# Two transformer blocks over 256 tokens with attention, convolution and feed-forward

A Trainium2 kernel in raw Bass, and a series of changes to it. Each change is traced through the code, then its result is given.

The kernel records one instruction list per engine in `prog` and emits the five lists in a block at the end; `op` and `dma` return (semaphore, count) tokens (`op` returns `None` when `inc` is false), and `waits_of` turns the tokens given to a later instruction into waits, dropping those that the engine has already waited for. Weights stream through `W32` in units that `pump` loads on the `sp` queue, and are held as high and low float32r parts in `WH` and `WL`. SBUF buffers sit at fixed offsets, so many names share bytes at different times and tokens decide when a reuse is allowed. Activations live in `X` (two 128-token rows, `tb` 0 and 1, of 1024 columns), are normalised into `S1`, turned on the Tensor engine and split into `AH` and `AL` for the matmuls. Between the two blocks `between_norms` applies a gain held in `g1b` and two normalisations, and the last loop scales each row by `g2b` and stores it to `out`.

## The inputs

The reference program's inputs, by name, type and shape:

~~~text
x: float32 [1, 256, 1024]
c: float32 [1, 1024]
ctx: float32 [1, 256, 1024]
c_ctx: float32 [1024]
w_ada: float32 [1, 1024, 6144]
b_ada: float32 [1, 6144]
norm1_g: float32 [1, 1024]
norm2_g: float32 [1, 1024]
w_in: float32 [1, 1024, 2560]
dw_kernel: float32 [1, 31, 512]
dw_bias: float32 [1, 512]
conv_ln_g: float32 [1, 512]
conv_ln_b: float32 [1, 512]
rpb: float32 [1, 8, 15, 31]
w_out: float32 [1, 1024, 1024]
w_mlp1: float32 [1, 1024, 4096]
w_mlp2: float32 [1, 4096, 1024]
final_g: float32 [1024]
norm_mix_2: float32 [1, 1024]
w_in_2: float32 [1, 1024, 4808]
w_up_a_2: float32 [1, 512, 1024]
w_up_b_2: float32 [1, 512, 1024]
w_out_2: float32 [1, 1024, 1024]
norm_ffn_2: float32 [1, 1024]
w_gate_2: float32 [1, 1024, 2816]
w_up_2: float32 [1, 1024, 2816]
w_down_2: float32 [1, 2816, 1024]
norm_final_2: float32 [1024]
~~~

## The kernel

This version passes the check below. Parts that the changes do not touch are left out, as marked.

~~~python
import numpy as np
import concourse.bass as bass
from concourse import mybir
from contextlib import ExitStack
F32 = mybir.dt.float32
F32R = mybir.dt.float32r
ALU = mybir.AluOpType
ACT = mybir.ActivationFunctionType
AX = mybir.AxisListType
D = 1024
T = 256
NH = 8
EPS = 1e-6
NEG = -1e30
SENT = -3e38
IDX_SCALE = (64 ** -0.5) * (8 ** -0.5)
FF2 = 2816
KB = 1024
RW = 4
RH = 4
AHEAD = 3
AHEAD_ADA = 1
AHEAD_FIRST = 3
UB = 8 * KB
def build_program(nc, d, out):
    ctx = ExitStack()
    with ctx:
        base = 16512
        def at(name, off_kb, shape, dt=F32):
            return nc.alloc_sbuf_tensor_at(name, shape, dt, offset=base + int(off_kb * KB))
        W32 = [at(f"W32_{i}", 8 * i, [128, 2048]) for i in range(RW)]
        WH = [at(f"WH_{i}", 32 + 8 * i, [128, 2048], F32R) for i in range(RH)]
        WL = [at(f"WL_{i}", 64 + 8 * i, [128, 2048], F32R) for i in range(RH)]
        X = at("X", 96, [128, 2, D])
        o = 104
        g1b = at("g1b", o, [128, D])
        g2b = at("g2b", o + 4, [128, D])
        lnC = at("lnC", o + 8, [128, 384])
        caus = at("caus", o + 9.5, [128, 384])
# ... lines 40 to 56 left out
        def M(name, off, shape, dt=F32):
            return at(name, m0 + off, shape, dt)
        S1 = M("S1", 0, [128, 2, D])
        S2 = M("S2", 8, [128, 2048])
        AH = M("AH", 16, [128, 8, 256], F32R)
        AL = M("AL", 24, [128, 8, 256], F32R)
        CH = M("CH", 32, [128, 8, 256], F32R)
        CL = M("CL", 40, [128, 8, 256], F32R)
        rows1 = [M(f"rows1_{i}", 32 + 2 * i, [4, 512]) for i in range(4)]
        XC = M("XC", 48, [128, 2, D])
        XC2 = M("XC2", 56, [128, 2, D])
        hTc = M("hTc", 0, [128, 8, 256])
        Q = M("Q", 48, [128, 2, 512])
        Kt = M("Kt", 52, [128, 2, 512])
        V = M("V", 56, [128, 2, 512])
        KC = M("KC", 60, [128, 2, 512])
        VC = M("VC", 64, [128, 2, 512])
        U = M("U", 68, [128, 2, 512])
        G = M("G", 72, [128, 2, 512])
        cacc = M("cacc", 72, [128, 4, 256])
        ccen = M("ccen", 68, [128, 4, 256])
        hp = M("hp", 76, [128, 4, 288])
        csq = M("csq", 76, [128, 4, 256])
        tmp = M("tmp", 80.5, [128, 512])
        QR = M("QR", 0, [128, 2, 512])
        KR = M("KR", 4, [128, 2, 512])
        qrT = M("qrT", 32, [128, 4, 256])
        qT = M("qT", 36, [128, 4, 256])
        kT = M("kT", 40, [128, 4, 256])
        kcT = M("kcT", 44, [128, 4, 256])
        bias = [M(f"bias{i}", 8 + 2 * i, [128, 2, 256]) for i in range(4)]
        O1 = M("O1", 0, [128, 2, 512])
        rows2 = [M(f"rows2_{i}", 4 + 2 * i, [4, 512]) for i in range(2)]
        P1 = [M(f"P1_{i}", 48 + 2 * i, [128, 512]) for i in range(2)]
        PT1 = [M(f"PT1_{i}", (52, 54, 83)[i], [128, 512]) for i in range(3)]
        s1 = [M(f"s1_{i}", 60 + i, [128, 256]) for i in range(2)]
        crs = M("crs", 62, [128, 256])
        hid = [M(f"hid{i}", 32 + 4 * i, [128, 2, 512]) for i in range(2)]
        HH = [M(f"HH{i}", 40 + 4 * i, [128, 4, 256], F32R) for i in range(2)]
        HL = [M(f"HL{i}", 48 + 4 * i, [128, 4, 256], F32R) for i in range(2)]
        rel = [M(f"rel{i}", 56 + 2 * i, [128, 512]) for i in range(2)]
        raw = [M(f"raw{i}", 32 + 4 * i, [128, 2, 512]) for i in range(2)]
        rr = [M(f"rr{i}", 40 + 4 * i, [128, 2, 512]) for i in range(2)]
        qiT = M("qiT", 48, [128, 4, 256])
        qbT = M("qbT", 52, [128, 4, 256])
        qaT = M("qaT", 56, [128, 4, 256])
        kaT = M("kaT", 60, [128, 4, 256])
        va = M("va", 64, [128, 2, 512])
        kiT = M("kiT", 68, [128, 256])
        kbT = M("kbT", 69, [128, 256])
        small = M("small", 70, [128, 2, 200])
        skk = [M(f"skk{i}", 72 + i, [128, 2, 128]) for i in range(2)]
        Ob = M("Ob", 74, [128, 2, 512])
        mB = M("mB", 78, [128, 384])
        P2 = [M(f"P2_{i}", 1.5 * i, [128, 384]) for i in range(2)]
        PT2 = [M(f"PT2_{i}", (3, 4.5, 83)[i], [128, 384]) for i in range(3)]
        s2 = [M(f"s2_{i}", 6 + 1.5 * i, [128, 384]) for i in range(2)]
        rlu = [M(f"rlu{i}", 9 + 1.5 * i, [128, 384]) for i in range(2)]
        Oa = M("Oa", 12, [128, 2, 512])
        sco = M("sco", 74, [128, 384])
        ga = M("ga", 32, [128, 2, D])
        gb = M("gb", 40, [128, 2, D])
        YH = [M(f"YH{i}", 56 - 8 * i, [128, 4, 256], F32R) for i in range(2)]
        YL = [M(f"YL{i}", 60 - 8 * i, [128, 4, 256], F32R) for i in range(2)]
        ZN = M("ZN", 74, [128, 2, D])
        mrg = M("mrg", 0, [128, 2, D])
        mt = [M(f"mt{i}", 64 + 2 * i, [128, 512]) for i in range(2)]
        bank = [ctx.enter_context(nc.psum_tensor(f"bank{i}", [128, 512], F32)) for i in range(8)]
        bfree = [[] for _ in range(8)]
        prog = {e: [] for e in ("pe", "act", "dve", "pool", "sp")}
        value = {}
        seen = {e: {} for e in prog}
        def waits_of(e, toks):
            need = {}
            todo = list(toks)
            while todo:
                t = todo.pop()
                if t is None:
                    continue
                if isinstance(t, list):
                    todo.extend(t)
                    continue
                need[t[0]] = max(need.get(t[0], 0), t[1])
            outw = []
            for s, v in need.items():
                if seen[e].get(s, 0) < v:
                    seen[e][s] = v
                    outw.append((s, v))
            return outw
        def op(e, fn, *toks, inc=True):
            w = waits_of(e, toks)
            if inc:
                value[e] = value.get(e, 0) + 1
            prog[e].append((w, fn, e if inc else None, 1))
            return (e, value.get(e, 0)) if inc else None
        def dma(e, dst, src, sem, *toks):
            w = waits_of(e, toks)
            value[sem] = value.get(sem, 0) + 16
            prog[e].append((w, lambda q, dst=dst, src=src: q.dma_start(dst, src), sem, 16))
            return (sem, value[sem])
        def pe(fn, *t, inc=True):
            return op("pe", fn, *t, inc=inc)
        def act(fn, *t):
            return op("act", fn, *t)
        def dve(fn, *t):
            return op("dve", fn, *t)
        def mm(o_, l, r, start, stop, *t, inc=False):
            return pe(lambda e: e.matmul(o_, l, r, start=start, stop=stop), *t, inc=inc)
        def copy(e, o_, i_, *t):
            if e == "act":
                return act(lambda q: q.activation(o_, i_, ACT.Copy), *t)
            return dve(lambda q: q.tensor_copy(o_, i_), *t)
        def tt(o_, a, b, alu, *t):
            return dve(lambda q: q.tensor_tensor(o_, a, b, alu), *t)
        def tsc(o_, a, s1_, s2_, a0, a1, *t):
            if a1 is None:
                return dve(lambda q: q.tensor_scalar(o_, a, s1_, None, a0), *t)
            return dve(lambda q: q.tensor_scalar(o_, a, s1_, s2_, a0, a1), *t)
        def stt(o_, a, s, b, a0, a1, *t):
            return dve(lambda q: q.scalar_tensor_tensor(o_, a, s, b, a0, a1), *t)
        units = []
        def add_unit(parts, lo="dve"):
            units.append((parts, lo))
            return len(units) - 1
        def unit_of(w, k0, nk, cols, lo="dve"):
            wid = sum(c[1] for c in cols)
            parts, c0 = [], 0
            for n0, cw in cols:
                src = w[k0 * 128:(k0 + nk) * 128, n0:n0 + cw].rearrange("(k p) n -> p k n", p=128)
                parts.append((c0, cw, src))
                c0 += cw
            return add_unit((nk, wid, parts), lo)
# ... lines 189 to 194 left out
        def w32_view(u):
            nk, wid, _ = units[u][0]
            return W32[u % RW][:, 0:nk * wid].rearrange("p (k n) -> p k n", k=nk)
        def pump(u):
            moved = True
            while moved:
                moved = False
                n = state["l"]
                if n < len(units) and (n < RW or (n - RW) in rel_w32):
                    (nk, wid, parts), _ = units[n]
                    v = w32_view(n)
                    for c0, cw, src in parts:
                        tk = dma("sp", v[:, :, c0:c0 + cw], src, f"w{n % RW}", rel_w32.get(n - RW))
                    unit_dma[n] = tk
                    state["l"] += 1
# ... lines 210 to 254 left out
        def col_units(w, cols, kt=8, lo="dve"):
            return [unit_of(w, k0, 4, cols, lo) for k0 in range(0, kt, 4)]
        def lo_first(u):
            return "pool" if u in (4,9) else "dve"
# ... lines 259 to 303 left out
        def tokmaj(ap):
            return ap.rearrange("(t p) n -> p t n", p=128)
        t_cs = dma("act", cs[:, :], d["cs"], "d_cs")
        pump(-AHEAD - 1)
        t_x = dma("act", X[:, :, :], tokmaj(d["x"]), "d_x")
        t_vec = dma("pool", vec[:, :], d["vec"], "d_vec")
        t_ident = dma("pool", ident[:, :], d["ident"], "d_id")
        bada = d["b_ada"]
        t_ones = op("pool", lambda q: q.memset(ones[:, :], 1.0))
# ... lines 313 to 320 left out
        t_ch = dve(lambda q: q.tensor_copy(csx[:, :, 0:2], csv), t_cs)
        t_csx = [t_ch, tt(csx[:, :, 2:4], csv, csx[:, :, 0:2].bitcast(F32), ALU.subtract, t_ch)]
        comb = vec[0:4, 200:202]
        tq = {"n": 0}
        def tbank():
            b = 6 + tq["n"] % 2
            tq["n"] += 1
            w = bfree[b]
            bfree[b] = []
            return b, w
        def transposes(blocks, *toks):
            b, w = tbank()
            for i, (c, src) in enumerate(blocks):
                dst = bank[b][:, c * 128:c * 128 + 128]
                tk = pe(lambda e, dst=dst, src=src: e.transpose(dst, src, ident[:, :]),
                        w, list(toks), t_ident, inc=(i == len(blocks) - 1))
            return b, tk
# ... lines 338 to 349 left out
        def flat(ap):
            return ap.rearrange("p a b -> p (a b)")
        def split_tb(src, nj, H, L, k0, tb, *toks):
            b, tk = transposes([(i, src[:, tb, i * 128:i * 128 + 128]) for i in range(nj)], *toks)
            pv = bank[b][:, 0:nj * 128].rearrange("p (j n) -> p j n", j=nj)
            hv = H[:, k0:k0 + nj, tb * 128:tb * 128 + 128]
            lv = L[:, k0:k0 + nj, tb * 128:tb * 128 + 128]
            a = act(lambda q: q.activation(hv, pv, ACT.Copy), tk, list(toks))
            c = tt(lv, pv, hv.bitcast(F32), ALU.subtract, a, tk, list(toks))
            bfree[b] = [c]
            return [a, c], tk
        nstat = {"n": 0}
        def col():
            nstat["n"] += 1
            assert nstat["n"] <= 94
            return stat[:, nstat["n"] - 1:nstat["n"]]
        def square(src, junk, *toks):
            c = col()
            return c, act(lambda q: q.activation(junk, src, ACT.Square, scale=1.0 / 32, accum_out=c), *toks)
        def power(src, t):
            c = col()
            return c, op("pool", lambda q: q.tensor_tensor(c, src, stat[:, 94:95], ALU.pow), t, t_eps)
        def rstd(parts):
            c = col()
            s0, t0 = parts[0]
            if len(parts) == 2:
                m = tsc(c, s0, parts[1][0], EPS, ALU.add, ALU.add, t0, parts[1][1])
            else:
                m = tsc(c, s0, EPS, None, ALU.add, None, t0)
            return power(c, m)
        hTv = S2[:, :].rearrange("p (k t) -> p k t", k=8)
        def norm_scale(src, tb, r, rt_, *free):
            return [tsc(S1[:, tb, 0:512], src[:, tb, 0:512], r, None, ALU.mult, None, rt_, list(free)),
                    act(lambda q: q.activation(S1[:, tb, 512:1024], src[:, tb, 512:1024], ACT.Copy, scale=r),
                        rt_, list(free))]
        def norm_turn(tb, tx, H, L, Av, Bv, *free):
            toks = []
            for i in range(2):
                b, tk = transposes([(j, S1[:, tb, (4 * i + j) * 128:(4 * i + j) * 128 + 128]) for j in range(4)], tx[i])
                ts = slice(tb * 128, tb * 128 + 128)
                ks = slice(4 * i, 4 * i + 4)
                sv, hv, lv = hTv[:, ks, ts], H[:, ks, ts], L[:, ks, ts]
                if i == 1:
                    ev = [act(lambda q, j=j: q.activation(
                        hTv[:, 4 + j, ts], bank[b][:, j * 128:j * 128 + 128], ACT.Identity,
                        bias=Bv[:, 4 + j:5 + j] if Bv is not None else 0.0, scale=Av[:, 4 + j:5 + j]), tk, list(free))
                        for j in range(4)]
                    bfree[b] = ev
                else:
                    pv = bank[b][:, :].rearrange("p (j n) -> p j n", j=4)
                    ev = tt(sv, pv, Av[:, ks].unsqueeze(2).to_broadcast([128, 4, 128]), ALU.mult, tk, list(free))
                    bfree[b] = [ev]
                    if Bv is not None:
                        ev = tt(sv, sv, Bv[:, ks].unsqueeze(2).to_broadcast([128, 4, 128]), ALU.add, ev)
                a = copy("act" if i else "dve", hv, sv, ev, list(free))
                c = tt(lv, sv, hv.bitcast(F32), ALU.subtract, a, ev, list(free))
                toks += [[a, c]] * 4
            return toks
        def residual(n, tb, bk, tok, gate, *free):
            xv = X[:, tb, 512 * n:512 * n + 512]
            yv = S1[:, tb, 512 * n:512 * n + 512]
            if gate is None:
                t = tt(xv, bank[bk][:, :], xv, ALU.add, tok, list(free))
                bfree[bk] = [t]
            else:
                t = tt(yv, bank[bk][:, :], gate[:, 512 * n:512 * n + 512], ALU.mult, tok, list(free))
                bfree[bk] = [t]
                t = tt(xv, xv, yv, ALU.add, t)
            return t
        def halves(n):
            return slice(512 * n, 512 * n + 512)
        def pairs(ktoks, k0, n, tb):
            return [ktoks[k][tb] for k in range(k0, k0 + n)]
# ... lines 423 to 450 left out
        def norm_in(src, ready, xh, *free):
            ts = []
            for tb in range(2):
                r, rt_ = rstd([square(src[:, tb, :], xh[:, tb, :], ready, list(free))])
                ts.append(tsc(xh[:, tb, :], src[:, tb, :], r, None, ALU.mult, None, rt_))
            return ts
# ... lines 457 to 486 left out
        def rows_of(n, tk, b, c0, w):
            t = copy("act" if n // 2 else "dve", rows1[n][:, :], bank[4 + n // 2][0:4, :], tk)
            bfree[4 + n // 2] = [t]
            for j in range(4):
                c = c0 + 2 * j
                m = mm(bank[b][:, c:c + 2], rows1[n][:, j * 128:j * 128 + 128], comb, True, True, t, t_vec, w,
                       inc=(j == 3))
            return m
# ... lines 495 to 521 left out
        def first_parts(nm, h):
            u = u_in[nm][h]
            res = []
            for tb in range(2):
                pump(u)
                bk = 2 * (nm == "b") + tb
                res.append(part(u, (AH, AL, 4 * h, tb, bk, (0, 512), h == 0, h == 1, pairs(kx, 4 * h, 4, tb)), tb == 1))
            return res
# ... lines 530 to 555 left out
        def turn_u():
            for j in range(0, 4, 2):
                b, tk = transposes([(2 * i + tb, U[:, tb, (j + i) * 128:(j + i) * 128 + 128])
                                    for i in range(2) for tb in range(2)], tu)
                t = copy("act", hp[:, j:j + 2, 15:271], bank[b][:, :].rearrange("p (j n) -> p j n", j=2), tk)
                bfree[b] = [t]
                t_hp.append(t)
            bg.append(conv())
# ... lines 564 to 576 left out
        def background(n):
            def go():
                for _ in range(n):
                    while bg:
                        try:
                            next(bg[0])
                            break
                        except StopIteration:
                            bg.pop(0)
            return go
# ... lines 587 to 610 left out
        def load_bias(h):
            if h < NH:
                bias_tok[h] = dma("pool", bias[h % 4][:, :, :], tokmaj(d["rpb"][h]), f"d_b{h % 4}", bias_free[h % 4])
# ... lines 614 to 633 left out
        def turn_qk(*what):
            for src, dst, ts in what:
                e_, p_ = to_features(src, 4, dst, ["act", "dve"], ts, turn_free)
                t_qk.append(e_)
                t_pqk.append(p_)
        turn_free = []
        def ctx_done():
            turn_free.append(("pe", value["pe"]))
# ... lines 642 to 685 left out
        def fill(n=1):
            for _ in range(n):
                next(ada, None)
        def conv_norm():
# ... lines 690 to 694 left out
            for c in range(4):
                t.append(stt(ccen[:, c, :], mu[:, 0:256], -1.0 / 512, cacc[:, c, :], ALU.mult, ALU.add, tk, conv_last,
                             tu, t_hp))
            bfree[b] = t
# ... lines 699 to 710 left out
            yield
            t = tt(ccen[:, :, :], ccen[:, :, :], crs[:, :].unsqueeze(1).to_broadcast([128, 4, 256]), ALU.mult, t, tsq)
            tn = [act(lambda q, c=c: q.activation(cacc[:, c, :], ccen[:, c, :], ACT.Silu, bias=v_lnb[:, c:c + 1],
                                                  scale=v_lng[:, c:c + 1]), t) for c in range(4)]
            yield
            ch = act(lambda q: q.activation(flat(AH[:, 4:8, :]), flat(cacc[:, :, :]), ACT.Copy), tn, gdone)
            cl = tt(flat(AL[:, 4:8, :]), flat(cacc[:, :, :]), flat(AH[:, 4:8, :]).bitcast(F32), ALU.subtract, ch, tn, gdone)
            k_conv.extend([[[ch, cl], [ch, cl]]] * 4)
            yield
        k_conv = []
        cn = conv_norm()
        its = [(h, tb) for h in range(NH) for tb in range(2)]
        st = {}
        def scores1(n):
            h, tb = its[n]
            b = n % 2
            r = slice(64 * (h % 2), 64 * (h % 2) + 64)
            w = bfree[b]
            bfree[b] = []
            mm(bank[b][:, 0:256], qrT[r, h // 2, tb * 128:tb * 128 + 128], kT[r, h // 2, :], True, True, w, t_qk)
            st["s", n] = mm(bank[b][:, 256:512], qT[r, h // 2, tb * 128:tb * 128 + 128], kcT[r, h // 2, :],
                            True, True, inc=True)
        pv_tok = {}
        pe_tr = {}
        obank = (2, 3)
        def soft1(n):
            h, tb = its[n]
            b = n % 2
            m1, m2, mg = mneg[:, 2 * n:2 * n + 1], mneg[:, 2 * n + 1:2 * n + 2], rl[:, 16 + n:17 + n]
            a = dve(lambda q: q.reduce_max(m1, bank[b][:, 256:512], AX.X), st["s", n])
            bt = bias[h % 4][:, tb, :]
            a = dve(lambda q: q.tensor_tensor_reduce(out=s1[b][:, :], in0=bank[b][:, 0:256], in1=bt, scale=1.0,
                                                     scalar=m1, op0=ALU.add, op1=ALU.max, accum_out=m2),
                    a, bias_tok[h], t_pqk, st.get(("e", n - 2)))
            bias_free[h % 4] = [a]
            g = tsc(mg, m2, -1.0, None, ALU.mult, None, a)
            e1_ = act(lambda q: q.activation(P1[b][:, 0:256], s1[b][:, :], ACT.Exp, bias=mg,
                                             accum_out=lsum[:, 2 * n:2 * n + 1]), g, t_pqk, pe_tr.get(n - 2))
            e2_ = act(lambda q: q.activation(P1[b][:, 256:512], bank[b][:, 256:512], ACT.Exp, bias=mg,
                                             accum_out=lsum[:, 2 * n + 1:2 * n + 2]), g, pe_tr.get(n - 2))
            bfree[b] = [a, e2_]
            st["e", n] = [e1_, e2_]
        def turn1(n):
            b, tk = transposes([(i, P1[n % 2][:, i * 128:i * 128 + 128]) for i in range(4)], st["e", n])
            pe_tr[n] = tk
            t = copy("act" if n % 2 or n < 12 else "dve", PT1[n % 3][:, :], bank[b][:, :], tk, pv_tok.get(n - 3), t_pqk)
            bfree[b] = [t]
            st["t", n] = t
        def pv1(n):
            h, tb = its[n]
            ob = obank[tb]
            w = [st["t", n], tv_, tvc]
            if h == 0:
                w.append(bfree[ob])
# ... lines 765 to 791 left out
        n16 = lsum[:, 0:32].rearrange("p (n r) -> p n r", r=2)
        t = tt(rl[:, 32:48], n16[:, :, 0], n16[:, :, 1], ALU.add, st["e", 15])
        t_rl = dve(lambda q: q.reciprocal(rl[:, 48:64], rl[:, 32:48]), t)
        rlv = rl[:, 48:64].rearrange("p (h t) -> p h t", t=2)
        def o_out(O_, ob, tb, rv_, *toks):
            t = tt(O_[:, tb, :].rearrange("p (h e) -> p h e", e=64),
                   bank[ob][:, :].rearrange("p (h e) -> p h e", e=64),
                   rv_.unsqueeze(2).to_broadcast([128, 8, 64]), ALU.mult, list(toks))
            bfree[ob] = [t]
            return t
        t_o = [o_out(O1, 2 + tb, tb, rlv[:, :, tb], t_rl, pv_tok[14 + tb], t_pqk) for tb in range(2)]
        t_A2 = stt(A2[:, :], mod2[:, 8:16, 0], 1.0, v_n2, ALU.add, ALU.mult, ada2)
        t_B2 = dve(lambda q: q.tensor_copy(modB[:, 0, :], mod2[:, 0:8, 0]), ada2, kx)
        t_rope2 = dma("pool", rope2[:, :, :, :], d["rope2"], "d_r2", t_mod1)
        t_lnC = dma("pool", lnC[:, :], d["lnC"], "d_lc", t_mod1)
        t_caus = dma("pool", caus[:, :], d["caus"], "d_ca", t_mod1)
        fill(20)
        ready = [[], []]
        sq = [[], []]
        def out_parts(us, tb, ktoks, after):
            for u, n, k0, first, last in us:
                pump(u)
                tok = part(u, (AH, AL, k0, tb, 2 * n + tb, (0, 512), first, last, pairs(ktoks[k0 // 4], 0, 4, tb)), tb == 1)
                if last:
                    after(n, tb, tok)
        def out1(n, tb, tok):
            t = residual(n, tb, 2 * n + tb, tok, g1b, t_x, tx_x, ada2, t_o, kk_out[0])
            ready[tb].append(t)
            sq[tb].append(square(X[:, tb, halves(n)], S1[:, tb, halves(n)], t))
        kk_out = [None, k_conv]
        us_out = [(u_out[0], 0, 4, True, False), (u_out[1], 1, 4, True, False),
                  (u_out[2], 0, 0, False, True), (u_out[3], 1, 0, False, True)]
# ... lines 824 to 826 left out
        out_parts(us_out[2:4], 0, kk_out, out1)
        r_, rt_ = rstd(sq[0])
        wo0 = ("pe", value["pe"])
        tx0 = norm_scale(X, 0, r_, rt_)
        out_parts(us_out[0:2], 1, kk_out, out1)
        kh0 = norm_turn(0, tx0, AH, AL, A2, modB[:, 0, :], t_A2, t_B2, wo0)
        out_parts(us_out[2:4], 1, kk_out, out1)
        wo_pe = ("pe", value["pe"])
        kh = [[kh0[k], None] for k in range(8)]
        tx_h = [tx0]
        r_, rt_ = rstd(sq[1])
        tx_h.append(norm_scale(X, 1, r_, rt_))
        t_fg = dma("pool", g1b[:, :], d["final_g"].to_broadcast([128, D]), "d_fg", ready)
        def turn_late(kt, tx, *args):
            for k, t in enumerate(norm_turn(1, tx, *args)):
                kt[k][1] = t
        hfree = [[wo_pe, t_qk, st["e", 15], pv_tok], [wo_pe]]
        hid_free = [[wo_pe], [wo_pe]]
        hh_free = [[wo_pe], [wo_pe]]
        attn_done = [pv_tok[15], pv_tok[14], p4]
        hh_tok = {}
        def half_chunk(us, kt, tb, bk):
            for i, u in enumerate(us):
                pump(u)
                tok = part(u, (AH, AL, 4 * i, tb, bk, (0, 512), i == 0, i == 1, pairs(kt, 4 * i, 4, tb)), tb == 1)
            return tok
        def up1(c, tb, bk=None):
            bk = 4 + tb if bk is None else bk
            r = half_chunk(u_m1[c], kh, tb, bk)
            rv_ = rel[tb][:, :]
            a = act(lambda q: q.activation(rv_, bank[bk][:, :], ACT.Relu), r, st.get(("sq", tb)), attn_done)
            bfree[bk] = [a]
            s = act(lambda q: q.activation(hid[c % 2][:, tb, :], rv_, ACT.Square), a, hid_free[c % 2], attn_done)
            st["sq", tb] = s
            st["hid", c, tb] = s
        def turn_hid(c, nj, tb):
            tk, p_ = split_tb(hid[c % 2], nj, HH[c % 2], HL[c % 2], 0, tb, st["hid", c, tb], hh_free[c % 2], attn_done)
            hh_tok.setdefault(c, [[None, None] for _ in range(nj)])
            for k in range(nj):
                hh_tok[c][k][tb] = tk
            if tb == 0:
                hid_free[c % 2] = []
            hid_free[c % 2] = hid_free[c % 2] + [p_]
# ... lines 870 to 878 left out
                                   pairs(hh_tok[c], 2 * j, 2, tb)), False)
                    if tb == 1 and n == 1:
                        rel_hl.append(tok)
                r.append(tok)
            if tb == 1:
                hh_free[c % 2] = [tok]
            return r
        def feed_forward(nc_, nj, up, dn, early, late=None):
            up(0, 0)
            early()
            up(1, 0, 0)
            up(0, 1)
            turn_hid(0, nj, 0)
            up(1, 1, 1)
            turn_hid(0, nj, 1)
            for c in range(1, nc_):
                if c > 1:
                    up(c, 0)
                if c == nc_ - 1:
                    down(dn[c - 1], c - 1, 0, False, False)
                    up(c, 1)
                    turn_hid(c, nj, 0)
                    r0 = down(dn[c], c, 0, False, True)
                    turn_hid(c, nj, 1)
                    yield r0, 0
                    down(dn[c - 1], c - 1, 1, False, False)
                    yield down(dn[c], c, 1, False, True, late), 1
                else:
                    if c > 1:
                        up(c, 1)
                    for tb in range(2):
                        down(dn[c - 1], c - 1, tb, c == 1, False)
                    for tb in range(2):
                        turn_hid(c, nj, tb)
        ff = feed_forward(8, 4, up1, u_m2,
                          lambda: turn_late(kh, tx_h[1], AH, AL, A2, modB[:, 0, :], t_A2, t_B2, wo_pe),
                          lambda: between_turn(0))
        r_, _ = next(ff)
        kh_pe = ("pe", value["pe"])
        xr = [[], []]
        k2 = [[None, None] for _ in range(8)]
        tx_2 = []
        def between_turn(tb):
            for k, t in enumerate(norm_turn(tb, tx_2[tb], AH, AL, v_mix, None, kh_pe)):
                k2[k][tb] = t
        zn_free = [attn_done, wo_pe, k_conv]
        def between_norms(tb, r):
            zs = []
            for n in range(2):
                t = residual(n, tb, 2 * n + tb, r[n], g2b, ada2, kh, ready[tb], tx_h)
                junk = rel[tb][:, :]
                s1_ = square(X[:, tb, halves(n)], junk, t, st["sq", tb], [z[1][1] for z in zs])
                zv = ZN[:, tb, halves(n)]
                t = tt(zv, X[:, tb, halves(n)], g1b[:, halves(n)], ALU.mult, t, t_fg, zn_free)
                zs.append((s1_, square(zv, junk, t, s1_[1]), t))
            r1, t1 = rstd([z[0] for z in zs])
            cz, cr, c2 = col(), col(), col()
            tz = tsc(cz, zs[0][1][0], zs[1][1][0], None, ALU.add, None, zs[0][1][1], zs[1][1][1])
            t2 = tsc(cr, cz, r1, r1, ALU.mult, ALU.mult, tz, t1)
            r2, t2 = rstd([(cr, t2)])
            t2 = tsc(c2, r2, r1, None, ALU.mult, None, t2, t1)
            tx_ = norm_scale(ZN, tb, c2, t2, [z[2] for z in zs], [z[1][1] for z in zs])
            tx_2.append(tx_)
            xr[tb] = [tsc(X[:, tb, :], ZN[:, tb, :], r1, None, ALU.mult, None, t1, tx_)]
        between_norms(0, r_)
        r_, _ = next(ff)
        gdone2 = ("pe", value["pe"])
        between_norms(1, r_)
        hfin = [hh_tok[7], hh_tok[6], gdone2]
        rawf = [[hfin], [hfin]]
        rrf = [[hfin], [hfin]]
        cnt = {"n": 0}
        prev = None
        def project(nm, scale, after=None, r=None):
            nonlocal prev
            i = cnt["n"] % 2
            cnt["n"] += 1
            bk = (0, 1) if i else (2, 3)
            if r is None:
                r = chunk(u_in2[nm], [(AH, AL, k2, bk)], after=after)
            else:
                bk = (4, 5)
            ts = []
            for tb in range(2):
                t = tm(bk[tb], raw[i][:, tb, :], "act", scale, r[tb], rawf[i])
                prev = rope(rr[i][:, tb, :], raw[i][:, tb, :], 8, rope2, 32, tb, [t, t_rope2], prev, rrf[i])
                ts.append(prev)
            rawf[i] = ts
            return i, ts
        def small_part(tb):
            for i, u in enumerate(u_in2["s"]):
                pump(u)
                tok = part(u, (AH, AL, 4 * i, tb, 2 + tb, (0, 200), i == 0, i == 1, pairs(k2, 4 * i, 4, tb)), tb == 1)
            return tok
        r_qi = [half_chunk(u_in2["qi"], k2, 0, 4)]
        between_turn(1)
        r = [small_part(0)]
        r_qi.append(half_chunk(u_in2["qi"], k2, 1, 5))
        r.append(small_part(1))
        it_qi = project("qi", 1.0, r=r_qi)
        t_nf = dma("pool", g2b[:, :], d["norm_final"].to_broadcast([128, D]), "d_nf", xr)
        t_sm = []
        for tb in range(2):
            t = act(lambda q, tb=tb: q.activation(small[:, tb, :], bank[2 + tb][:, 0:200], ACT.Copy), r[tb], hfin)
            bfree[2 + tb] = [t]
            t_sm.append(t)
        t_kk = []
        for i, c0 in ((0, 0), (1, 128)):
            for tb in range(2):
# ... lines 988 to 997 left out
        def turn_proj(it, dst, eng=("act", "dve")):
            i, ts = it
            e_, p_ = to_features(rr[i], 4, dst, eng, ts, hfin)
            rrf[i] = p_
            return e_
        t_qi = turn_proj(it_qi, qiT)
        def dots():
            acc = [None, None]
            for h in range(NH):
# ... lines 1007 to 1013 left out
                a = act(lambda q, rv_=rv_, b=b: q.activation(rv_[:, :], bank[b][:, 128:512], ACT.Relu), tk,
                        st.get(("rf", h % 2)), k2)
                bfree[b] = [a]
                yield
                new = []
                for tb in range(2):
                    cc = slice(0, 128) if tb == 0 else slice(128, 384)
                    wv = small[:, tb, 192 + h:193 + h]
                    if h == 0:
                        acc[tb] = tsc(sco[:, cc], rv_[:, cc], wv, None, ALU.mult, None, a, prev)
                    else:
                        acc[tb] = stt(sco[:, cc], rv_[:, cc], wv, sco[:, cc], ALU.mult, ALU.add, a, acc[tb])
                    new.append(acc[tb])
                st["rf", h % 2] = new
                yield
            t = stt(sco[:, :], sco[:, :], IDX_SCALE, caus[:, :], ALU.mult, ALU.add, acc, t_caus)
            lt = [t, t]
            for _ in range(8):
# ... lines 1032 to 1035 left out
                for tb in range(2):
# ... lines 1037 to 1039 left out
                    yield
            t = tsc(mB[:, :], sco[:, :], SENT, None, ALU.is_equal, None, lt, hfin)
            t = tsc(mB[:, :], mB[:, :], -1.0, -NEG, ALU.add, ALU.mult, t)
            st["mB"] = tt(mB[:, :], mB[:, :], caus[:, :], ALU.add, t)
            yield
        it_qa = project("qa", 0.125)
# ... lines 1046 to 1070 left out
        def gfill():
            next(gs, None)
        ky = []
        def split_a():
            sp_ = [split_tb(Oa, 4, YH[0], YL[0], 0, tb, t_oa[tb], a_done) for tb in range(2)]
            ky.append([[sp_[0][0], sp_[1][0]]] * 4)
        def attend(name, qT_, kTs, vs, bias_, O_, btok, col, obs, extra):
            S, E, TR, PTt, PVt = {}, {}, {}, {}, {}
            def scores(h):
                b = h % 2
                r_ = slice(64 * (h % 2), 64 * (h % 2) + 64)
                w = bfree[b]
                bfree[b] = []
                kk = kTs(h)
                mm(bank[b][:, 128:256], qT_[r_, h // 2, 0:128], kk[r_, 0:128], True, True, w, extra)
                S[h] = mm(bank[b][:, 256:512], qT_[r_, h // 2, 128:256], kk[r_, :], True, True, inc=True)
            def soft(h):
                b = h % 2
                es = []
                fr = []
                for tb in range(2):
# ... lines 1092 to 1099 left out
                    fr.append(a)
                    g = tsc(mg, m1, -1.0, None, ALU.mult, None, a)
                    es.append(act(lambda q, cc=cc, mg=mg, i=i: q.activation(
                        P2[b][:, cc], s2[b][:, cc], ACT.Exp, bias=mg, accum_out=lsum[:, i:i + 1]), g, TR.get(h - 2)))
                bfree[b] = fr
                E[h] = es
            def turn(h):
                b, tk = transposes([(i, P2[h % 2][:, i * 128:i * 128 + 128]) for i in range(3)], E[h])
                TR[h] = tk
                t = copy("act" if h % 2 else "dve", PT2[h % 3][:, :], bank[b][:, 0:384], tk, PVt.get(h - 3))
                bfree[b] = [t]
                PTt[h] = t
# ... lines 1112 to 1145 left out
        t_ob, last_e = attend("b", qbT, lambda h: kbT[:, :],
                              lambda h: [small[:, i, 64:128] for i in range(2)], mB, Ob, st["mB"], 16, (2, 3),
                              [t_qb, t_kiT, k2, tx_2])
        for _ in range(20):
# ... lines 1150 to 1153 left out
        def up(i, bks):
            us = (u_upa, u_upb)[i]
            for n in range(2):
                for tb in range(2):
                    pump(us[n])
                    bk = bks[n][tb]
                    t_m["r", i, n, tb] = part(us[n], (YH[i], YL[i], 0, tb, bk, (0, 512), True, True,
                                                      pairs(ky[i], 0, 4, tb)), tb == 1)
# ... lines 1162 to 1166 left out
        for n in range(2):
            for tb in range(2):
                bk = bks[0][n][tb]
                t_m[n, tb] = tt(mrg[:, tb, halves(n)], bank[bk][:, :], ga[:, tb, halves(n)], ALU.mult,
                                t_m["r", 0, n, tb], t_ga, ypt)
                bfree[bk] = [t_m[n, tb]]
        up(1, bks[1])
        for tb in range(2):
            for n in range(2):
                bk = bks[1][n][tb]
                mv = mrg[:, tb, halves(n)]
                t = tt(mt[tb][:, :], bank[bk][:, :], gb[:, tb, halves(n)], ALU.mult, t_m["r", 1, n, tb], t_gb,
                       t_m.get(("f", tb)), ypt)
                bfree[bk] = [t]
                t_m[n, tb] = tt(mv, mv, mt[tb][:, :], ALU.add, t, t_m[n, tb])
                t_m["f", tb] = t_m[n, tb]
        allm = [t_m[n, tb] for n in range(2) for tb in range(2)]
        km = [[None, None] for _ in range(8)]
        for tb in range(2):
            for i in range(2):
                tk, _ = split_tb(mrg[:, :, 512 * i:512 * i + 512], 4, AH, AL, 4 * i, tb, t_m[0, tb], t_m[1, tb], ypt)
                for k in range(4):
                    km[4 * i + k][tb] = tk
        ready = [[], []]
        sq = [[], []]
        def out2(n, tb, tok):
            t = residual(n, tb, 2 * n + tb, tok, None, xr, tx_2)
            ready[tb].append(t)
            sq[tb].append(square(X[:, tb, halves(n)], S1[:, tb, halves(n)], t, allm, km))
        us_out = [(u_out2[n][i], n, 4 * i, i == 0, i == 1) for i in range(2) for n in range(2)]
        kk_out = [km[0:4], km[4:8]]
        out_parts(us_out, 0, kk_out, out2)
        wo0 = ("pe", value["pe"])
        r_, rt_ = rstd(sq[0])
        tx_f = [norm_scale(X, 0, r_, rt_)]
        out_parts(us_out[0:2], 1, kk_out, out2)
        kf = [[t, None] for t in norm_turn(0, tx_f[0], AH, AL, v_ffn, None, wo0)]
        out_parts(us_out[2:4], 1, kk_out, out2)
        wo_pe = ("pe", value["pe"])
        r_, rt_ = rstd(sq[1])
        tx_f.append(norm_scale(X, 1, r_, rt_))
        attn_done = [wo_pe, allm]
        hid_free = [[wo_pe, allm], [wo_pe, allm]]
        hh_free = [[wo_pe, allm], [wo_pe, allm]]
        hh_tok.clear()
        def upg(c, tb, bk=None):
            bk = 4 + tb if bk is None else bk
            r = half_chunk(u_gu[c], kf, tb, bk)
            rv_ = rel[tb][:, 0:256]
            a = act(lambda q: q.activation(rv_, bank[bk][:, 0:256], ACT.Silu), r, st.get(("sq2", tb)), attn_done)
            s = tt(hid[c % 2][:, tb, 0:256], bank[bk][:, 256:512], rv_, ALU.mult, a, hid_free[c % 2])
            bfree[bk] = [s]
            st["sq2", tb] = s
            st["hid", c, tb] = s
        ff = feed_forward(11, 2, upg, u_dn, lambda: turn_late(kf, tx_f[1], AH, AL, v_ffn, None, wo_pe))
        t_out = []
        for r_, tb in ff:
            sq_ = []
            for n in range(2):
                t = residual(n, tb, 2 * n + tb, r_[n], None, ready, tx_f)
                sq_.append(square(X[:, tb, halves(n)], S1[:, tb, halves(n)], t, kf))
            r_, rt_ = rstd(sq_)
            for n in range(2):
                hn = halves(n)
                t = stt(S1[:, tb, hn], X[:, tb, hn], r_, g2b[:, hn], ALU.mult, ALU.mult, rt_, t_nf, kf)
                t_out.append(dma("sp", out[tb * 128:tb * 128 + 128, hn], S1[:, tb, hn], f"d_o{tb}{n}", t))
        prog["sp"].append((t_out, None, None, 0))
        assert state["l"] == len(units) and state["s"] == len(units)
        sems = {s: ctx.enter_context(nc.semaphore(f"s_{s}")) for s in value}
        block = ctx.enter_context(nc.Block())
        def emit(name):
            def run(eng):
                for waits, fn, sem, by in prog[name]:
                    for s, v in waits:
                        eng.wait_ge(sems[s], v)
                    if fn is not None:
                        ins = fn(eng)
                        if sem is not None:
                            ins.then_inc(sems[sem], by)
            return run
        block.sync(emit("sp"))
        block.gpsimd(emit("pool"))
        block.scalar(emit("act"))
        block.vector(emit("dve"))
        block.tensor(emit("pe"))
def rope_tables(pos_of, width):
    n = width // 2
    t = np.arange(T)
    inv = np.float32(10000.0) ** (-np.arange(n, dtype=np.float32) / np.float32(n))
    cols_c, cols_s = [], []
    for pos in pos_of(t):
        ang = pos.astype(np.float32)[:, None] * inv[None, :].astype(np.float32)
        c, s = np.cos(ang.astype(np.float32)), np.sin(ang.astype(np.float32))
        cols_c += [c, c]
        cols_s += [-s, s]
    tab = np.stack([np.concatenate(cols_c, 1), np.concatenate(cols_s, 1)], 1).astype(np.float32)
    return np.ascontiguousarray(tab.reshape(2, 128, 2, 64).transpose(1, 0, 2, 3))
def packed(m):
    return np.ascontiguousarray(np.concatenate([m[:128, :128], m[128:, :]], 1).astype(np.float32))
def kernel(**inputs):
    import concourse.bacc as bacc
    from concourse.bass_utils import run_bass_kernel_spmd
    a = {k: np.asarray(v) for k, v in inputs.items()}
    def fm(v):
        v = v.reshape(-1)
        return v.reshape(-1, 128).T
    bada = a["b_ada"].reshape(-1)
    comb = np.zeros((128, 2), np.float32)
    comb[[0, 1, 2, 3], [0, 1, 0, 1]] = 1.0
    vec = np.concatenate([
        fm(a["norm1_g"]), fm(a["norm2_g"]), fm(bada[0:2048]), fm(bada[3072:5120]),
# ... lines 1278 to 1304 left out
    d = {k[3:]: nc.dram_tensor(k, v.shape, mybir.dt.from_np(v.dtype), kind="ExternalInput").ap()
         for k, v in arrays.items()}
    out = nc.dram_tensor("out", (T, D), F32, kind="ExternalOutput").ap()
# ... lines 1308 to 1311 left out
~~~

## The check

Each version is built for the chip and then run in the instruction-level simulator with its race detector on. The run must end, and the outputs must be finite and agree with the reference within bounds. A version can fail by a data race (a PSUM bank conflict among them), a semaphore race, a deadlock, NaN or inf, wrong values, a read of memory that it has not written, or a refusal by the build. The simulator fills memory that was never written with NaN and refuses most reads of bytes that still belong to an earlier tile.

## Change 1, to the kernel above

~~~diff
--- before.py
+++ after.py
@@ -1226,10 +1226,8 @@
                 t = residual(n, tb, 2 * n + tb, r_[n], None, ready, tx_f)
                 sq_.append(square(X[:, tb, halves(n)], S1[:, tb, halves(n)], t, kf))
             r_, rt_ = rstd(sq_)
-            for n in range(2):
-                hn = halves(n)
-                t = stt(S1[:, tb, hn], X[:, tb, hn], r_, g2b[:, hn], ALU.mult, ALU.mult, rt_, t_nf, kf)
-                t_out.append(dma("sp", out[tb * 128:tb * 128 + 128, hn], S1[:, tb, hn], f"d_o{tb}{n}", t))
+            t = stt(S1[:, tb, :], X[:, tb, :], r_, g2b[:, :], ALU.mult, ALU.mult, rt_, t_nf, kf)
+            t_out.append(dma("sp", out[tb * 128:tb * 128 + 128, :], S1[:, tb, :], f"d_o{tb}", t))
         prog["sp"].append((t_out, None, None, 0))
         assert state["l"] == len(units) and state["s"] == len(units)
         sems = {s: ctx.enter_context(nc.semaphore(f"s_{s}")) for s in value}
~~~

The change replaces the per-half final scaling and store with one `stt` and one `dma` for each `tb`, on a semaphore `d_o{tb}`. Two things are to be checked: whether `rt_` orders the full-width write of `S1` after both residuals and both squares of that `tb`, and whether the closing wait on `t_out` covers every store to `out`.

`rstd(sq_)` emits a `tsc` on the Vector engine that waits for both `square` tokens of this `tb`. `power` on the `pool` list waits for that `tsc` and returns `rt_`. Each `square` itself waits for `t` of its `residual`, and for `kf`, whose tokens follow the transposes that read `S1`. Residual, square, sum and power are thus joined by semaphores, and the `stt` carries `rt_`. Both halves of `X[:, tb, :]` are final and both discarded writes into `S1[:, tb, :]` have landed before the full-width write. `t_nf` belongs to the load of all of `g2b[:, :]`.

`dma` raises its semaphore by 16 and returns the new count, so `t_out` holds (`d_o0`, 16) and (`d_o1`, 16). The two stores cover rows 0 to 127 and 128 to 255 with all 1024 columns, which is the whole of `out`, and each waits for its own `stt`. The closing `sp` entry waits for both counts. The Trainium skill's page "DMA: Bandwidth & Descriptors" says that the full 16 means all data landed, so no store is outstanding at the end.

Verdict: it passes the check.

Result: the version passed the check.

## Change 2, to the kernel above

~~~diff
--- before.py
+++ after.py
@@ -118,7 +118,6 @@
         gb = M("gb", 40, [128, 2, D])
         YH = [M(f"YH{i}", 56 - 8 * i, [128, 4, 256], F32R) for i in range(2)]
         YL = [M(f"YL{i}", 60 - 8 * i, [128, 4, 256], F32R) for i in range(2)]
-        ZN = M("ZN", 74, [128, 2, D])
         mrg = M("mrg", 0, [128, 2, D])
         mt = [M(f"mt{i}", 64 + 2 * i, [128, 512]) for i in range(2)]
         bank = [ctx.enter_context(nc.psum_tensor(f"bank{i}", [128, 512], F32)) for i in range(8)]
@@ -921,25 +920,23 @@
         def between_turn(tb):
             for k, t in enumerate(norm_turn(tb, tx_2[tb], AH, AL, v_mix, None, kh_pe)):
                 k2[k][tb] = t
-        zn_free = [attn_done, wo_pe, k_conv]
         def between_norms(tb, r):
             zs = []
             for n in range(2):
                 t = residual(n, tb, 2 * n + tb, r[n], g2b, ada2, kh, ready[tb], tx_h)
-                junk = rel[tb][:, :]
-                s1_ = square(X[:, tb, halves(n)], junk, t, st["sq", tb], [z[1][1] for z in zs])
-                zv = ZN[:, tb, halves(n)]
-                t = tt(zv, X[:, tb, halves(n)], g1b[:, halves(n)], ALU.mult, t, t_fg, zn_free)
-                zs.append((s1_, square(zv, junk, t, s1_[1]), t))
+                s1_ = square(X[:, tb, halves(n)], S1[:, tb, halves(n)], t)
+                xv = X[:, tb, halves(n)]
+                t = tt(xv, xv, g1b[:, halves(n)], ALU.mult, t, s1_[1], t_fg)
+                zs.append((s1_, square(xv, S1[:, tb, halves(n)], t, s1_[1]), t))
             r1, t1 = rstd([z[0] for z in zs])
             cz, cr, c2 = col(), col(), col()
             tz = tsc(cz, zs[0][1][0], zs[1][1][0], None, ALU.add, None, zs[0][1][1], zs[1][1][1])
             t2 = tsc(cr, cz, r1, r1, ALU.mult, ALU.mult, tz, t1)
             r2, t2 = rstd([(cr, t2)])
             t2 = tsc(c2, r2, r1, None, ALU.mult, None, t2, t1)
-            tx_ = norm_scale(ZN, tb, c2, t2, [z[2] for z in zs], [z[1][1] for z in zs])
+            tx_ = norm_scale(X, tb, c2, t2, [z[2] for z in zs], [z[1][1] for z in zs])
             tx_2.append(tx_)
-            xr[tb] = [tsc(X[:, tb, :], ZN[:, tb, :], r1, None, ALU.mult, None, t1, tx_)]
+            xr[tb] = [tsc(X[:, tb, :], X[:, tb, :], r1, None, ALU.mult, None, t1, tx_)]
         between_norms(0, r_)
         r_, _ = next(ff)
         gdone2 = ("pe", value["pe"])
~~~

The change removes `ZN` and has `between_norms` multiply by `g1b`, normalise and rescale in place in `X`, with `S1` taking the junk output of `square`. Two things are to be checked: whether each in-place write of `X` comes after every read of the value it replaces, and whether each `S1` half is free when `square` and `norm_scale` write it.

Inside the loop `residual` writes half `n` of `X` and returns `t`. The first `square` reads that half after `t`; the in-place `tt(xv, xv, g1b...)` waits for `t` and `s1_[1]`, so it follows that read. The second `square` waits for the new `t`. `norm_scale` waits for both products, `z[2]`, and both second squares, `z[1][1]`. The last `tsc` on `X` waits for `tx_`, which holds the Vector token for columns 0:512 and the Scalar token for 512:1024. Every read of the old value therefore precedes its replacement, and the product with `g1b` is what `c2` and `r1` scale.

`residual` itself uses `S1[:, tb, halves(n)]` as `yv`: it waits for `kh`, whose tokens follow the transposes that read `S1`, and its second `tt` reads `yv` before `t` fires. The first `square` waits for `t`, and the second adds `s1_[1]`, so the two writes to one half are ordered. The halves are disjoint across `n`. `norm_scale` writes `S1` only after both `z[1][1]`, so no discarded square lands on top of it.

Verdict: it passes the check.

Result: the version passed the check.

## Change 3, to the kernel above

~~~diff
--- before.py
+++ after.py
@@ -937,9 +937,9 @@
             t2 = tsc(cr, cz, r1, r1, ALU.mult, ALU.mult, tz, t1)
             r2, t2 = rstd([(cr, t2)])
             t2 = tsc(c2, r2, r1, None, ALU.mult, None, t2, t1)
-            tx_ = norm_scale(ZN, tb, c2, t2, [z[2] for z in zs], [z[1][1] for z in zs])
+            tx_ = norm_scale(X, tb, c2, t2, [z[2] for z in zs], [z[1][1] for z in zs])
             tx_2.append(tx_)
-            xr[tb] = [tsc(X[:, tb, :], ZN[:, tb, :], r1, None, ALU.mult, None, t1, tx_)]
+            xr[tb] = [tsc(X[:, tb, :], X[:, tb, :], r1, None, ALU.mult, None, t1, tx_)]
         between_norms(0, r_)
         r_, _ = next(ff)
         gdone2 = ("pe", value["pe"])
~~~

The change makes `norm_scale` and the final `tsc` in `between_norms` read `X` instead of `ZN`. Two things are to be checked: whether the in-place `tsc` on `X` runs after both halves of `norm_scale` have read it, and whether `X` holds at that point the values, gain `g1b` included, from which `c2` and the later layers are defined.

`norm_scale` returns two tokens: the Vector `tsc` that reads columns 0:512 and the Scalar activation that reads 512:1024. The in-place `tsc` on `X` waits for `t1` and `tx_`, so both reads finish first. The first squares reach it through `rstd` and `t1`, and the `tt` that reads `X` into `zv` reaches it through `z[2]` in `norm_scale`. The order holds.

After `residual`, `X` holds the sum x. The gain enters at `tt(zv, X[:, tb, halves(n)], g1b[:, halves(n)], ALU.mult, ...)`, which writes z = x·g into `ZN` and leaves `X` as it was. `g1b` holds `final_g` by then, one factor per column. `r1` comes from the squares of x, but `cr` comes from the squares of z, and `c2` is the row factor that normalises z.

With the diff, `S1` receives x·`c2` in place of z·`c2`, and `X` receives x·`r1` in place of z·`r1`. Each column lacks its factor g, which a row factor cannot restore. `between_turn` feeds this `S1` to the second block, and `out2` adds onto this `X`, so the output has wrong values.

Verdict: it gives wrong values.

Result: the version gave wrong values.

~~~text
output 0 (1, 256, 1024): relative error 1.917e-01 (under 2e-2 is asked for); farthest at (0, 172, 704): -4.9360246658325195 for 1.8950976133346558
~~~
